# A change to a kernel

A Trainium2 kernel in raw Bass. Each change is traced through the code before it is run; then its result is given, and at the end why.

## The inputs

From the reference program:

~~~python
D_MODEL = 1024
BATCH = 1
SEQ = 256
DEPTH = 2
D_MIX = D_MODEL
MLA_HEADS = 4
MLA_NOPE = 128
MLA_ROPE = 64
MLA_V = 128
Q_LORA = 384
KV_LORA = 256
ROPE_BASE = 10000.0
Q_BLOCK = 128
MLA_W = MLA_HEADS * MLA_V
POOL_WINDOWS = (2, 4, 8, 16)
POOL_GROUPS = 4
POOL_CH = 64
POOL_W = POOL_GROUPS * POOL_CH
M_HEADS = 4
M_HEAD_DIM = 64
M_W = M_HEADS * M_HEAD_DIM
M_CONV = 4
M_CHUNK = 64
D_FF = 2816
FFN_CONV = 3
LN_EPS = 1e-5
RMS_EPS = 1e-6
ALPHA = (2 * DEPTH) ** 0.25
BETA = (8 * DEPTH) ** -0.25
IN_SIZES = (Q_LORA, KV_LORA, MLA_ROPE, POOL_W, M_W, M_W, M_W, M_HEADS, M_HEADS)
D_IN = Q_LORA + KV_LORA + MLA_ROPE + POOL_W + 3 * M_W + 2 * M_HEADS
CHUNK = 64
N_PREV_CHUNKS = 8
BAND = (N_PREV_CHUNKS + 1) * CHUNK
BAND_PAD = N_PREV_CHUNKS * CHUNK
D_CONV = D_MODEL // 2
D_ATT = D_MODEL - D_CONV
D_MIX_2 = D_CONV + D_ATT
HEAD_DIM = 64
N_HEADS = D_ATT // HEAD_DIM
CONV_WIDTH = 31
MAX_REL = 128
N_REL = 2 * MAX_REL + 1
D_IN_COLS = 2 * D_CONV + 3 * D_ATT
N_EXPERTS = 8
def setup_inputs(seed=0):
    out = dict(first_inputs(seed))
    for name, value in second_inputs(seed + 1).items():
        if name != "x":
            out[name + "_2"] = value
    return out
def setup_inputs(seed=0):
    import zlib
    import numpy as np
    out = dict(_drawn_inputs(seed))
    spreads = {}
    factors = {'g_qn': 8.0,
     'g_kvn': 8.0,
     's_pool': 8.0,
     'b_mconv': 8.0,
     'b_i': 8.0,
     'g_mh': 8.0,
     'b_fconv': 4.993,
     'norm_mix_g_2': 8.0,
     'norm_ffn_g_2': 3.49,
     'conv_b_2': 5.883,
     'conv_ln_g_2': 8.0,
     'conv_ln_b_2': 8.0,
     'q_norm_g_2': 8.0,
     'k_norm_g_2': 8.0,
     'moe_b_router_2': 31.698}
    for name, (base, spread) in spreads.items():
        noise = np.random.default_rng([zlib.crc32(name.encode()), seed]).standard_normal(out[name].shape)
        drawn = base * np.exp(spread * noise) if base else spread * noise
        out[name] = __import__('jax').numpy.asarray(drawn.astype(out[name].dtype))
    for name, factor in factors.items():
        out[name] = (out[name] * factor).astype(out[name].dtype)
    return out
~~~

## The kernel

This version passes the check below. Parts that the changes do not touch are left out, as marked.

~~~python
from contextlib import ExitStack
import concourse.bass as bass
import numpy as np
from concourse import mybir
F32 = mybir.dt.float32
F32R = mybir.dt.float32r
I32 = mybir.dt.int32
U32 = mybir.dt.uint32
ALU = mybir.AluOpType
ACT = mybir.ActivationFunctionType
AX_X = mybir.AxisListType.X
S = 256
D = 1024
DEPTH = 2
# ... lines 15 to 22 left out
NSLOT = 4
NHALF = 4
# ... lines 25 to 52 left out
    def up(self, *names):
        self.n += 1
        for name in names:
            self.value[name] = self.n
        return self.sem, 1
# ... lines 58 to 80 left out
    def wait_ge(self, sem, value):
        if value > self.seen.get(sem.name, 0):
            self.seen[sem.name] = value
            self.eng.wait_ge(sem, value)
class Norm:
    def __init__(self, name, src, kt, about, eps, ready, before, direct=2, sq="ACT"):
        self.name, self.src, self.kt, self.about, self.eps = name, src, kt, about, eps
        self.ready, self.before, self.direct, self.sq = ready, before, direct, sq
def build(nc, t, dense=False):
    with ExitStack() as ctx:
        def sb(name, shape, dt=F32):
            return ctx.enter_context(nc.sbuf_tensor(name, shape, dt))
# ... lines 93 to 101 left out
        RS = sb("RS", [128, 3, S])
        RSTD = sb("RSTD", [128, 3, S])
        assert nc.sbuf_base == hT_at + 4 * (3 * 2048 + 6 * S)
        cst_at = -(-nc.sbuf_base // 32) * 32
        cst = sb("cst", [128, CST_N])
        vec = sb("vec", [128, VEC_N])
        HH_at = -(-nc.sbuf_base // 32) * 32
        HH = sb("HH", [128, 8, S], F32R)
        HL = sb("HL", [128, 8, S], F32R)
        assert nc.sbuf_base == HH_at + 4 * 2 * 2048
        whi = sb("whi", [128, NHALF, HALF], F32R)
        wlo = sb("wlo", [128, NHALF, HALF], F32R)
# ... lines 114 to 122 stand in the diff
        small = sb("small", [128, 128])
        icnt = sb("icnt", [128, 1], I32)
        idx8 = sb("idx8", [128, 2, 8], U32)
        AREN = 14336
        base = -(-nc.sbuf_base // 32) * 32
        arena = sb("arena", [128, AREN])
        assert nc.sbuf_base == base + 4 * AREN
        def over(name, at, *shape):
            return nc.alloc_sbuf_tensor_at(name, [128, *shape], F32R, offset=base + 4 * at)
# ... lines 132 to 134 left out
        XG = [[over(f"xg{i}", 8192 + 2048 * i, 8, 2, 128) for i in range(2)],
              [nc.alloc_sbuf_tensor_at("xg_hh", [128, 8, 2, 128], F32R, offset=HH_at),
               nc.alloc_sbuf_tensor_at("xg_ht", [128, 8, 2, 128], F32R, offset=hT_at)]]
        PSEL = nc.alloc_sbuf_tensor_at("psel", [128, 2, NE, 128], F32R, offset=hT_at + 4 * 2048)
        YSL = nc.alloc_sbuf_tensor_at("ysl", [128, 1024], F32R, offset=hT_at + 4 * 4096)
        extra_at = [hT_at + 4 * (2 * 2048 + 1024), cst_at + 4 * (-(-CST_HEAD // 8) * 8)]
        assert 4 * (-(-CST_HEAD // 8) * 8 + 2048) <= 4 * CST_N
        EXTRA = [[nc.alloc_sbuf_tensor_at(f"extra_{x}{i}", [128, 1024], F32R, offset=at_ + 4096 * (x == "lo"))
                  for i, at_ in enumerate(extra_at)] for x in ("hi", "lo")]
        HSH = [over(f"hsh{i}", 12288 + 512 * i, 4, 128) for i in range(2)]
# ... lines 145 to 153 stand in the diff
        s_bias = [sem(f"bias_in_{i}") for i in range(DEPTH)]
        s_moe = sem("moe_lo")
        p_w, p_norm, p_lstm, p_mla, p_mod, p_att, p_rout = (
            Signal(sem(n)) for n in ("weights_used", "norm_sums", "lstm_products", "mla_products", "mod_sums",
                                     "att_products", "route_products"))
        a_hi, a_norm, a_proj, a_lstm, a_mla, a_mix, a_ffn, a_mod, a_att, a_rout = (
            Signal(sem(n)) for n in ("weights_hi", "norm_act", "proj_out", "lstm_act", "mla_act", "mix_hi", "ffn_act",
                                     "mod_act", "att_act", "route_act"))
        v_lo, v_norm, v_proj, v_lstm, v_mla, v_mix, v_res, v_ffn, v_mod, v_tap, v_att, v_rout, v_win = (
            Signal(sem(n)) for n in ("weights_lo", "norm_dve", "proj_dve", "lstm_dve", "mla_dve", "mix_lo", "residual",
                                     "ffn_dve", "mod_dve", "taps_dve", "att_dve", "route_dve", "windows"))
        g_pad, g_mod = (
# ... lines 166 to 178 left out
        def W(name, i=0, n=None):
            o, w = VEC[name]
            return vec[:, o + i:o + i + (n or 1)]
        ident, ones = C("ident"), C("ones")
# ... lines 183 to 201 left out
        def H(k, lo=0, hi=S):
            return HH[:, k, lo:hi], HL[:, k, lo:hi]
        chunks, CH = [], {}
# ... lines 205 to 253 left out
        def raw_tile(n):
            a, b = chunks[n][2]
            i = slot_of(n)
            one = ring_t[:, i, 0:a * b] if i < NSLOT else ring_2[:, i - NSLOT, 0:a * b]
            return one.rearrange("p (a b) -> p a b", a=a)
        loads, ARRIVED, HALVES, last_in = [0] * (NSLOT + 2), {}, {}, [None] * NHALF_MOE
        at = 0
        for n in range(len(chunks)):
# ... lines 262 to 267 left out
            for i in range(2):
                if by == "col":
                    part, kx, ky = raw[:, :, y // 2 * i:y // 2 * (i + 1)], x, y // 2
                else:
                    lo = (x + 1) // 2 * i
# ... lines 273 to 276 left out
                hi, lo_ = (x[:, h, 0:kx * ky] if h < NHALF else y[h - NHALF][:, 0:kx * ky]
                           for x, y in ((whi, EXTRA[0]), (wlo, EXTRA[1])))
                hi, lo_ = (x.rearrange("p (a b) -> p a b", a=kx) for x in (hi, lo_))
# ... lines 280 to 345 left out
        HTP = [[flat(x[i][:, :, :]).rearrange("p (i k s) -> p i k s", i=2, k=4) for x in (XGH, XGL)] for i in range(2)]
# ... lines 347 to 373 left out
        BANK = {}
        def pe_program(pe):
            freed, held, at = [[] for _ in range(8)], set(), [0]
            def take(*name, until):
                while at[0] % 8 in held:
                    at[0] += 1
                i = at[0] % 8
                at[0] += 1
                for signal, *end in freed[i]:
                    pe.wait_ge(*signal(*end))
                freed[i] = until
                BANK[name] = i
                return PS[i]
            def mm(out, lhsT, rhs, start, stop):
                return pe.matmul(out, lhsT, rhs, start=start, stop=stop, skip_group_check=True)
# ... lines 389 to 483 left out
            def spread(name, diag, until, waits):
                b = take(*name, until=until)
# ... lines 486 to 504 stand in the diff
            for k in range(8):
                norm_tile(N["ln0"], k)
            norm_finish(N["ln0"])
# ... lines 508 to 521 stand in the diff
                    for k in ks:
                        for i in range(2):
                            tm = mm(b[:, i:i + 1], SQ[:, k, 128 * i:128 * i + 128], ones[:, 0:1], i == 0 and k == ks[0],
                                    k == ks[-1])
# ... lines 526 to 533 stand in the diff
                bb = [take("v", l, i, until=[(a_lstm, "xv", l, i)]) for i in range(2)]
                for h_ in range(2):
                    w = half(n, h_)
                    for i in range(2):
                        for k in range(4):
# ... lines 539 to 546 stand in the diff
                for h_ in range(2):
                    w = half(n, h_)
                    for k in range(4):
# ... lines 550 to 557 stand in the diff
                    for g in range(2):
                        tm = pe.transpose(b[0:4, 256 * g + 128 * i:256 * g + 128 * i + 128], GT[:, i, 4 * g:4 * g + 4], ident)
# ... lines 560 to 577 left out
                for x in range(4):
                    if x % 2 == 0:
                        b = take("uk", l, x // 2, until=[(a_mla, "kn", l, x // 2)])
                    for k in range(2):
# ... lines 582 to 588 stand in the diff
                pe.wait_ge(*v_proj("rotated", l, "kr"))
                for u, (qt, heads) in enumerate(UNITS1):
                    kw = 512 // len(heads)
                    b = take("scores", l, u, until=[(v_mla, "masked", l, u)])
                    qs = slice(128 * qt, 128 * qt + 128)
                    for i, h in enumerate(heads):
                        o = b[:, kw * i:kw * i + kw]
                        mm(o, QN[:, h, qs], KN[:, h, 0:kw], True, False)
                        r = slice(32 * h, 32 * h + 32)
# ... lines 598 to 600 left out
                        elif u > 0:
# ... lines 602 to 657 left out
                for h in range(4):
                    b = take("pT", l, h, until=[(a_mla, "pt", l, h)])
                    for x, (u, p) in enumerate((at_of(UNITS1, S1, h, 0), at_of(UNITS1, S1, h, 1), at_of(UNITS1, S1, h, 1))):
                        pe.wait_ge(*v_mla("divided", l, u))
                        lo = 128 * (x == 2)
# ... lines 663 to 694 left out
            for l in range(DEPTH):
# ... lines 696 to 756 left out
                for h in range(8):
                    b = take("pT2", l, h, until=[(a_att, "pt", l, h)])
                    for x, (u, p) in enumerate((at_of(UNITS2, S2, h, 0), at_of(UNITS2, S2, h, 1), at_of(UNITS2, S2, h, 1))):
                        pe.wait_ge(*v_att("divided", l, u))
                        lo = 128 * (x == 2)
# ... lines 762 to 827 left out
            mm(b[:, 16:24], ones, msk[:, 1, :], False, True).then_inc(*p_rout.up(("counts",)))
# ... lines 829 to 835 left out
        def act_split(a, n, used=p_w, made=a_hi):
            a.wait_ge(*ARRIVED[n])
            for i in range(2):
                hi, _, part, before = HALVES[n, i]
                if before is not None:
                    a.wait_ge(*used("half", *before))
                a.activation(hi, part, ACT.Copy).then_inc(*made.up(("hi", n, i)))
        def act_program(a):
# ... lines 844 to 872 left out
            def affine(s, dst, gain, bias, then=False):
                a.wait_ge(s_vec, 16)
# ... lines 875 to 878 left out
                if not then:
                    for k in range(0, 8, 2):
# ... lines 881 to 900 stand in the diff
                a.activation(HH[:, k, :], src, ACT.Copy).then_inc(*a_mix.up(name))
# ... lines 902 to 908 stand in the diff
            norm_dev(N["ln0"])
            affine(N["ln0"], hT, lambda k: W("ln0_g", k), lambda k: W("ln0_b", k))
            for l in range(DEPTH):
                b = PS[BANK["w_in", l, 1]]
# ... lines 913 to 920 stand in the diff
                proj(("cqs1", l), SQ[:, 2, :], b[:, 0:S], ACT.Square)
# ... lines 922 to 936 stand in the diff
                    *a_mla.up(("dev_q", l)))
# ... lines 938 to 945 stand in the diff
                    a.wait_ge(*p_w("v", l, i, 1))
# ... lines 947 to 959 stand in the diff
                a.activation(ee, ee, ACT.Ln, bias=1.0).then_inc(*a_lstm.up(("ee", l)))
                for c in range(2):
                    a.wait_ge(*p_mla("uq", l, 2 * c + 1))
                    a.activation(QN[:, 2 * c:2 * c + 2, :], two(PS[BANK["uq", l, c]][:, :]), ACT.Copy).then_inc(
                        *a_mla.up(("qn", l, c)))
                for x in range(2):
                    a.wait_ge(*p_mla("uk", l, 2 * x + 1))
                    a.activation(KN[:, 2 * x:2 * x + 2, :], two(PS[BANK["uk", l, x]][:, :]), ACT.Copy).then_inc(
                        *a_mla.up(("kn", l, x)))
# ... lines 969 to 975 stand in the diff
                    for u in us:
                        nh = len(UNITS1[u][1])
# ... lines 978 to 984 left out
                for x, dst in enumerate((QM, KM)):
                    a.wait_ge(*p_lstm("qk", l, x))
                    a.activation(dst[:, :, :], two(PS[BANK["qk", l, x]][:, :]), ACT.Copy,
# ... lines 988 to 991 left out
                a.activation(acol, b[:, 0:8], ACT.Copy).then_inc(*a_lstm.up(("acol", l)))
# ... lines 993 to 1006 left out
                a.wait_ge(*p_w("w_in", l, 5, 1))
# ... lines 1008 to 1016 left out
                for i in range(2):
                    a.wait_ge(*p_mla("uv", l, i))
                    a.activation(Vm[:, i, :], PS[BANK["uv", l, i]][:, :], ACT.Copy).then_inc(*a_mla.up(("vm", l, i)))
                for h in range(4):
                    a.wait_ge(*p_mla("pT", l, h))
                    a.activation(PT1[:, h, :], PS[BANK["pT", l, h]][:, 0:384], ACT.Copy).then_inc(*a_mla.up(("pt", l, h)))
# ... lines 1023 to 1038 left out
                affine(N["ln1", l], hT, lambda k: W(f"ln1_g{l}", k), lambda k: W(f"ln1_b{l}", k))
                def middle(key, j):
                    a.wait_ge(*v_ffn("gated", *key, j))
                    a.activation(MIDH[:, j, :], GC[j % 3], ACT.Copy).then_inc(*a_ffn.up(("mid", *key, j)))
                for j in range(NJ):
                    two_ahead(CH["w_up", l, j])
                    gc, b = GC[j % 3], PS[BANK["w_up", l, j]]
                    if j >= 3:
                        a.wait_ge(*v_ffn("mid", "w_down", l, j - 3))
                    a.wait_ge(*p_w("w_up", l, j, 1))
                    a.activation(gc, b[:, S:512], ACT.Identity, bias=W(f"b_fconv{l}", j),
                                 scale=W(f"w_fconv{l}", 2 * NJ + j)).then_inc(*a_ffn.up(("tap", l, j)))
                    a.wait_ge(*v_ffn("conv", l, j))
# ... lines 1052 to 1064 stand in the diff
                if l == 0:
                    affine(N["ln2", 0], hT, lambda k: W("ln2_g0", k), lambda k: W("ln2_b0", k))
                else:
                    affine(N["ln2", 1], xT, lambda k: W("ln2_g1", k), lambda k: W("ln2_b1", k), then=True)
            def rms_modulated(which, l):
# ... lines 1070 to 1073 left out
                affine(s, hT, lambda k: amod[:, which, k:k + 1], lambda k: modT[:, l, sh + k:sh + k + 1],
                       then=(which, l) == (1, 1))
            for l in range(DEPTH):
# ... lines 1077 to 1084 left out
                def diagonals(m, lo, hi):
                    a.wait_ge(s_vec, 16)
                    a.wait_ge(*ready_h(("rms0", l), 7))
                    a.wait_ge(*p_w("w_in2", l, 0, 1))
                    for s in range(lo, hi):
                        a.activation(DG[m][s], ident, ACT.Copy, scale=W(f"conv_w{l}", 31 * m + 30 - s)).then_inc(
                            *a_att.up(("diag", l, m, s)))
                def convolved(m):
                    a.wait_ge(*p_att("taps", l, m))
                    a.activation(CA[:, m, :], PS[BANK["taps", l, m]][:, 0:S], ACT.Identity, bias=W(f"conv_b{l}", m)).then_inc(
# ... lines 1095 to 1103 left out
                def turned(x):
                    for i in range(2):
                        a.wait_ge(*p_att("qkT", l, x, i))
                        a.activation(QK[x][:, :, 128 * i:128 * i + 128],
                                     PS[BANK["qkT", l, x, i]][:, :].rearrange("p (c s) -> p c s", c=4), ACT.Copy,
                                     scale=W(f"{'qk'[x]}n_g{l}")).then_inc(*a_att.up(("qk", l, x, i)))
# ... lines 1110 to 1141 left out
                for i in range(2):
                    a.wait_ge(*p_w("rows", l, 2, i, 1, 1))
                    a.activation(V2[:, i, :], PS[BANK["rows", l, 2, i]][:, :], ACT.Copy).then_inc(*a_att.up(("v", l, i)))
                for h in range(8):
                    a.wait_ge(*p_att("pT2", l, h))
                    a.activation(PT2[:, h, :], PS[BANK["pT2", l, h]][:, 0:384], ACT.Copy).then_inc(*a_att.up(("pt", l, h)))
# ... lines 1148 to 1155 left out
                for j in range(2):
                    for m in (2 * j, 2 * j + 1):
                        a.wait_ge(*v_norm(s.name, "nrm", m))
                        a.activation(XC[:, m, :], XC[:, m, :], ACT.Silu, bias=W(f"cln_b{l}", m),
                                     scale=W(f"cln_g{l}", m)).then_inc(*a_norm.up((s.name, "silu", m)))
# ... lines 1161 to 1172 left out
                def middle2(j):
                    a.wait_ge(*v_ffn("gated", "ffn_down", j))
                    a.activation(MIDH[:, j, :], GC[j % 3], ACT.Copy).then_inc(*a_ffn.up(("mid", "ffn_down", j)))
                for j in range(NJ):
# ... lines 1177 to 1179 left out
                    a.wait_ge(*p_w("ffn_gu", j, 1))
                    a.activation(GC[j % 3], PS[BANK["ffn_gu", j]][:, S:512], ACT.Silu).then_inc(
# ... lines 1182 to 1194 stand in the diff
            for i in range(2):
                for g in range(2):
                    a.wait_ge(*p_rout("hn", i, g))
                    a.activation(HNH[:, i, 512 * g:512 * g + 512], PS[BANK["hn", i, g]][:, :], ACT.Copy).then_inc(
                        *a_rout.up(("hn", i, g)))
        def dve_split(v, n, made=a_hi, done=v_lo):
            for i in range(2):
                hi, lo, part, _ = HALVES[n, i]
                v.wait_ge(*made("hi", n, i))
                v.tensor_tensor(lo, part, hi.bitcast(F32), ALU.subtract).then_inc(*done.up(("lo", n, i)))
        def dve_program(v):
# ... lines 1206 to 1214 left out
            def norm_add(s, i, k):
# ... lines 1216 to 1220 left out
                else:
                    v.wait_ge(*v_norm(s.name, "acc", i, k - 1))
                v.wait_ge(*(squared(s, k) if i else v_norm(s.name, "xc", k)))
                v.tensor_tensor(RSTD[:, 1 + i, :], x[:, 0, :] if k == 1 else RSTD[:, 1 + i, :], x[:, k, :], ALU.add).then_inc(
                    *v_norm.up((s.name, "acc", i, k)))
            def norm_tile(s, k):
                src = s.src
                v.wait_ge(*s.ready(k))
                if s.about:
                    v.wait_ge(*p_norm(s.name, "pilot"))
                    v.tensor_tensor(XC[:, k, :], src[:, k, :], PS[BANK[s.name, "pilot"]][:, 0:S], ALU.subtract).then_inc(
# ... lines 1232 to 1242 left out
            def norm_finish(s):
                js = [(2 * j, 2 * j + 2) for j in range(s.kt // 2)]
                src = s.src
                b = PS[BANK[s.name, "sums"]]
                def centred(j):
                    lo, hi = js[j]
                    v.wait_ge(*p_norm(s.name, "mean"))
                    v.scalar_tensor_tensor(XC[:, lo:hi, :], bc(PS[BANK[s.name, "mean"]][:, 0:S], 2), -1.0 / s.kt, XC[:, lo:hi, :], ALU.mult,
                                           ALU.add).then_inc(*v_norm.up((s.name, "cen", j)))
                if s.about:
# ... lines 1253 to 1255 left out
                    v.scalar_tensor_tensor(RSTD[:, 0, :], b[:, 0:S], 1.0 / s.kt, RS[:, 0, :], ALU.mult, ALU.subtract).then_inc(
# ... lines 1257 to 1261 left out
                for j, (lo, hi) in enumerate(js):
# ... lines 1263 to 1266 left out
                    for ks in ((lo,), (hi - 1,)) if j == 0 else (range(lo, hi),):
                        k = slice(ks[0], ks[-1] + 1)
                        v.tensor_tensor(XC[:, k, :], src[:, k, :], bc(RSTD[:, 0, :], len(ks)), ALU.mult).then_inc(
                            *v_norm.up(*((s.name, "nrm", x) for x in ks)))
            def low_parts(s):
                for k in range(0, 8, 2):
                    v.wait_ge(*a_norm(s.name, "hh", k + 1))
# ... lines 1274 to 1307 stand in the diff
                v.wait_ge(*a_mix(*name))
                v.tensor_tensor(HL[:, k, :], src, HH[:, k, :].bitcast(F32), ALU.subtract).then_inc(*v_mix.up(name))
            def rotated(l, b, dst, key, before):
# ... lines 1311 to 1317 left out
                v.tensor_tensor(dst[:, 0, :], T5[:, 0, 0:S], T5[:, 1, S:512], ALU.subtract).then_inc(*v_proj.up(("rot0", l, key)))
                v.tensor_tensor(dst[:, 1, :], T5[:, 0, S:512], T5[:, 1, 0:S], ALU.add).then_inc(*v_proj.up(("rotated", l, key)))
            def softmax(l, u, S_u, b, nh, scale, bias, stat, products, made, exps):
# ... lines 1321 to 1323 left out
                v.scalar_tensor_tensor(s3, b[:, :].rearrange("p (h k) -> p h k", h=nh), scale, bias, ALU.mult, ALU.add).then_inc(
# ... lines 1325 to 1336 left out
            mod = modulation()
            for k in range(8):
                norm_tile(N["ln0"], k)
            split(CH["w_in", 0, 2])
# ... lines 1341 to 1354 stand in the diff
                v.wait_ge(*v_mla("inv_q", l))
                diagonal(inv4[:, 0:2], RS[:, 1, :]).then_inc(*v_mla.up(("diag", l, 0)))
# ... lines 1357 to 1361 left out
                v.wait_ge(s_vec, 16)
                v.wait_ge(*p_mla("q1", l))
                for k in range(3):
                    v.scalar_tensor_tensor(cq[:, k, :], cq[:, k, :], W(f"g_qn{l}", k), PS[BANK["q1", l]][:, 0:S], ALU.mult,
# ... lines 1366 to 1384 stand in the diff
                v.tensor_scalar(fp, b[0:4, S:512], W(f"b_f{l}")[0:4], None, ALU.add).then_inc(*v_lstm.up(("fp", l)))
                v.wait_ge(*v_lstm("fp", l))
                v.scalar_tensor_tensor(nab, fp, -1.0, fp, ALU.mult, ALU.min).then_inc(*v_lstm.up(("nab", l)))
                v.wait_ge(*a_lstm("ee", l))
                v.scalar_tensor_tensor(lf, fp, 0.0, ee, ALU.min, ALU.subtract).then_inc(*v_lstm.up(("lf", l)))
                v.wait_ge(*v_lstm("lf", l))
                v.tensor_tensor_scan(Bc, ones[0:4, 0:1].broadcast_to([4, S]), lf, 0.0, ALU.mult, ALU.add).then_inc(
                    *v_lstm.up(("B", l)))
                v.wait_ge(*v_lstm("B", l))
                v.tensor_tensor(aa, li, Bc, ALU.subtract).then_inc(*v_lstm.up(("a", l)))
# ... lines 1395 to 1397 left out
                v.tensor_tensor(fp, Bc, MM, ALU.add).then_inc(*v_lstm.up(("m", l)))
# ... lines 1399 to 1403 left out
                v.tensor_tensor(P1[:, :, 16:272], XP[:, :, 16:272], XP[:, :, 15:271], ALU.add).then_inc(*v_win.up(("w1", l)))
                v.wait_ge(*v_win("w1", l))
                v.tensor_tensor(P2[:, :, 16:272], P1[:, :, 16:272], P1[:, :, 14:270], ALU.add).then_inc(*v_win.up(("w2", l)))
                v.wait_ge(*v_win("w2", l))
                v.tensor_tensor(P3[:, 1, 16:272], P2[:, 1, 16:272], P2[:, 1, 12:268], ALU.add).then_inc(*v_win.up(("w3", l)))
                v.wait_ge(*v_win("w3", l))
                v.tensor_tensor(P2[64:128, 1, 16:272], P3[64:128, 1, 16:272], P3[64:128, 1, 8:264], ALU.add).then_inc(
# ... lines 1411 to 1420 left out
                v.tensor_tensor(P1[:, :, 16:272], P1[:, :, 16:272], XP[:, :, 16:272], ALU.subtract).then_inc(*v_win.up(("py", l)))
                split(CH["w_in", l, 5])
                v.wait_ge(*a_proj("xqk", l))
                for m in range(2):
                    v.tensor_scalar(CV[:, m, :], XQK[:, m, :], W(f"w_mconv{l}", 6 + m), W(f"b_mconv{l}", m), ALU.mult,
                                    ALU.add).then_inc(*v_lstm.up(("tap", l, 0, m)))
                for s in range(1, 4):
                    for m in range(2):
                        v.wait_ge(*v_lstm("tap", l, s - 1, m))
# ... lines 1430 to 1436 stand in the diff
                    kw = 512 // nh
                    mask = causal[:, 256 - kw:256].unsqueeze(1).broadcast_to([128, nh, kw])
# ... lines 1439 to 1443 left out
                for h in range(4):
                    b = PS[BANK["selh", l, h]]
                    v.wait_ge(*p_lstm("selh", l, h))
                    v.tensor_tensor(EX[:, h, 0:S], b[:, 0:S], future, ALU.add).then_inc(*v_lstm.up(("ex0", l, h)))
                    v.tensor_tensor(EX[:, h, S:384], b[:, 128:S], future[:, 0:128], ALU.add).then_inc(*v_lstm.up(("ex1", l, h)))
# ... lines 1449 to 1472 left out
                v.tensor_tensor(HM, HM, each(tot), ALU.subtract).then_inc(*v_lstm.up(("centred", l)))
# ... lines 1474 to 1490 left out
                for c in range(4):
                    ahead(CH["w_out", l, c])
                    for m in range(2):
                        n = 2 * c + m
                        v.wait_ge(*p_w("w_out", l, c, m))
                        v.scalar_tensor_tensor(xT[:, n, :], hT[:, n, :], ALPHA, PS[BANK["w_out", l, c, m]][:, 0:S], ALU.mult,
                                               ALU.add).then_inc(*v_res.up(("out", l, n)))
# ... lines 1498 to 1552 left out
            for l in range(DEPTH):
                rms_modulated(0, l)
                gates_done = set()
                def taps(*tiles):
                    at = [0] * len(tiles)
# ... lines 1558 to 1666 left out
            def low_of_rows(i):
                for g in range(2):
                    h = slice(512 * g, 512 * g + 512)
                    v.wait_ge(*a_rout("hn", i, g))
                    v.tensor_tensor(HNL[:, i, h], PS[BANK["hn", i, g]][:, :], HNH[:, i, h].bitcast(F32), ALU.subtract).then_inc(
                        *v_rout.up(("hnl", i, g)))
            v.wait_ge(*p_w("router",))
            v.tensor_tensor(lg, PS[BANK["router",]][:, 0:16].rearrange("p (i e) -> p i e", i=2),
                            W("brout", 0, 8).unsqueeze(1).broadcast_to([128, 2, 8]), ALU.add).then_inc(*v_rout.up(("lg",)))
# ... lines 1676 to 1680 left out
            v.tensor_tensor(dif, mx8[:, :, 1], mx8[:, :, 0], ALU.subtract).then_inc(*v_rout.up(("dif",)))
# ... lines 1682 to 1684 left out
            v.tensor_scalar(wden, ex, 1.0, None, ALU.add).then_inc(*v_rout.up(("den",)))
# ... lines 1686 to 1689 left out
            for i in range(2):
# ... lines 1691 to 1699 left out
                v.scalar_tensor_tensor(cmb[:, i, :], msk[:, i, :], w0[:, i:i + 1], oh1, ALU.mult, ALU.add).then_inc(
                    *v_rout.up(("cmb", i)))
                v.wait_ge(*v_rout("cmb", i))
                v.tensor_tensor(msk[:, i, :], msk[:, i, :], oh, ALU.add).then_inc(*v_rout.up(("msk", i)))
# ... lines 1704 to 1706 left out
            v.scalar_tensor_tensor(pos, b[:, 0:16].rearrange("p (i e) -> p i e", i=2), 1.0, msk, ALU.add, ALU.mult).then_inc(
                *v_rout.up(("pos1",)))
            v.wait_ge(*v_rout("pos1"))
            v.tensor_scalar(pos, pos, -1.0, None, ALU.add).then_inc(*v_rout.up(("pos",)))
            v.reduce_max(cmx, b[:, 16:24], AX_X).then_inc(*v_rout.up(("cmx",)))
            v.wait_ge(*v_rout("cmx"))
            v.tensor_copy(icnt[:, :], cmx).then_inc(*v_rout.up(("count",)))
# ... lines 1714 to 1720 stand in the diff
                    g.memset(p, 1.0 if p is not None and len(p.shape) == 4 else 0.0).then_inc(*g_pad.up(("pads", l)))
            for l in range(DEPTH):
# ... lines 1723 to 1725 left out
        def sp_program(sp):
            for s, lo in ((s_x, 0), (s_x2, 4)):
                sp.dma_start(xT[:, lo:lo + 4, :], t["xT"][:, lo:lo + 4, :]).then_inc(s, 16)
            def modulation():
                for n in range(96):
                    if n >= 2:
                        sp.wait_ge(*v_mod("acc", n - 2))
# ... lines 1733 to 1751 stand in the diff
                if j < 0:
                    if n >= NSLOT:
                        sp.wait_ge(*raw_read(n - NSLOT))
                elif j >= 8:
                    sp.wait_ge(s_moe, 2 * (j - 8) + 2)
                elif j >= 6:
                    sp.wait_ge(*lo_made(n - 6, 1))
                elif j < NSLOT:
                    sp.wait_ge(*raw_read(n - NSLOT))
# ... lines 1761 to 1767 stand in the diff
        def in_use(used):
            return lambda *name: (p_w if name[1] < first_moe else used)(*name)
        def stage(n):
            at = first_moe + 6 * n - (2 if n > 0 else 0)
            up = 2 if n < len(seq) else 0
            return {"gate": range(at, at + up), "up": range(at + up, at + 2 * up),
                    "down": range(at + 2 * up, at + 2 * up + (2 if n > 0 else 0))}
        steps = range(len(seq) + 1)
        END = NFB - 1
        def pe_routed(pe, tail):
            misc = [0, [list(tail[6]), list(tail[7])]]
            tail = list(tail)
            def take(*name, until):
                i = misc[0] % 2
                misc[0] += 1
                for signal, *end in misc[1][i]:
                    pe.wait_ge(*signal(*end))
                misc[1][i] = until
                BANK[name] = 6 + i
                return PS[6 + i]
            def mm(out, lhsT, rhs, start, stop):
                return pe.matmul(out, lhsT, rhs, start=start, stop=stop, skip_group_check=True)
# ... lines 1790 to 1793 left out
            def half(n, i):
                pe.wait_ge(*(lo_made if n < first_moe + 2 else lambda *x: moe_lo["r"]("lo", *x))(n, i))
                return HALVES[n, i][0:2]
            def gather(p, g, x, bank=None):
# ... lines 1798 to 1808 left out
                for k in range(2):
                    for i in range(2):
                        at = 128 * (2 * g + k)
# ... lines 1812 to 1944 left out
        def dve_routed(v):
# ... lines 1946 to 1979 left out
            for n in steps:
# ... lines 1981 to 1984 left out
                if n > 0:
                    hi, lo = (flat(x[(n - 1) % 2][:, :, :]) for x in (HSH, HSL))
# ... lines 1987 to 2106 left out
        def dve_everywhere(v):
# ... lines 2108 to 2115 left out
            for n in steps:
                if n < len(seq):
# ... lines 2118 to 2120 left out
                    for i in range(2):
# ... lines 2122 to 2124 left out
                        hi, lo = (z[:, i, :, :].rearrange("p k s -> p (k s)") for z in HTP[n % 2])
# ... lines 2126 to 2284 left out
    up = x["w_up"].reshape(DEPTH, D, 2, NJ, 128).transpose(0, 1, 3, 2, 4).reshape(DEPTH, D, 2 * FF)
# ... lines 2286 to 2337 left out
~~~

## The check

Each version is built for the chip and then run in the instruction-level simulator with its race detector on. The run must end, and the outputs must be finite and agree with the reference within bounds. A version can fail by a data race, a semaphore race, a deadlock, NaN or inf, wrong values, a read of memory that it has not written, or a refusal by the build. The simulator fills memory that was never written with NaN and refuses most reads of bytes that still belong to an earlier tile.

## Change 1, to the kernel above

~~~diff
--- before.py
+++ after.py
@@ -114,9 +114,8 @@
         side_at = -(-nc.sbuf_base // 32) * 32
         side = sb("side", [128, 3072])
         assert nc.sbuf_base == side_at + 4 * 3072
-        acc_hi = sb("acc_hi", [128, 1024], F32R)
+        side_2 = sb("side_2", [128, 1024])
         assert nc.sbuf_base == side_at + 4 * 4096
-        one_r = sb("one_r", [128, 2], F32R)
         modT = sb("modT", [128, DEPTH, 48])
         amod = sb("amod", [128, 2, 8])
         cact = sb("cact", [128, 8])
@@ -145,9 +144,8 @@
         HSL = [over(f"hsl{i}", 13312 + 512 * i, 4, 128) for i in range(2)]
         PS = [ctx.enter_context(nc.psum_tensor(f"bank{i}", [128, 512], F32)) for i in range(8)]
         ring_2 = nc.alloc_sbuf_tensor_at("ring_2", [128, 2, 2048], F32, offset=side_at)
-        acc_lo = nc.alloc_sbuf_tensor_at("acc_lo", [128, 1024], F32R, offset=side_at + 4 * 2048)
         side_in = [side[:, 1024 * i:1024 * i + 1024] for i in range(2)]
-        side_acc = side[:, 2048:3072]
+        side_acc = [side[:, 2048:3072], side_2[:, :]]
         s_slot = [sem(f"slot_{i}") for i in range(NSLOT + 2)]
         s_side = [sem(f"ada_in_{i}") for i in range(2)]
         s_cst, s_cst2, s_vec, s_x, s_x2, s_out = (sem(n) for n in ("cst_in", "cst2_in", "vec_in", "x_in", "x2_in", "out_stored"))
@@ -486,19 +484,17 @@
                 pe.wait_ge(*waits)
                 mm(b[:, 0:S], ones, diag, True, True).then_inc(*p_mla.up(name))
             def modulation():
-                yield
+                for _ in range(10):
+                    yield
                 for l in range(DEPTH):
                     for g in range(6):
-                        for _ in range(10):
+                        b = take("mod", l, g, until=[(v_mod, "mod", l, g)])
+                        pe.wait_ge(*v_mod("acc", 8 * (6 * l + g) + 7))
+                        for j in range(8):
+                            tm = mm(b[:, j:j + 1], side_acc[g % 2][:, 128 * j:128 * j + 128], ones[:, 0:1], True, True)
+                        tm.then_inc(*p_mod.up(("mod", l, g)))
+                        for _ in range(8):
                             yield
-                        b = take("mod", l, g, until=[(v_mod, "mod", l, g)])
-                        pe.wait_ge(*v_mod("lo", l, g))
-                        for j in range(8):
-                            js = slice(128 * j, 128 * j + 128)
-                            mm(b[:, 2 * j:2 * j + 2], acc_hi[:, js], one_r[:, :], True, False)
-                            tm = mm(b[:, 2 * j:2 * j + 2], acc_lo[:, js], one_r[:, :], False, True)
-                        tm.then_inc(*p_mod.up(("mod", l, g)))
-                        yield
                 while True:
                     yield
             mod = modulation()
@@ -508,14 +504,8 @@
             for l in range(DEPTH):
                 src = IN[l]
                 pair_whole(("w_in", l, 1), [(a_proj, "cqs0", l)])
-                for _ in range(2):
-                    next(mod)
                 pair(("w_in", l, 2), src, [(a_proj, "xp1", l)])
-                for _ in range(2):
-                    next(mod)
                 pair(("w_in", l, 3), src, [(a_proj, "ckvs", l)])
-                for _ in range(2):
-                    next(mod)
                 def sums(name, squares, ks, until):
                     b = take(*name, until=until)
                     pe.wait_ge(*squares)
@@ -526,8 +516,6 @@
                     tm.then_inc(*p_mla.up(name))
                 sums(("q_sums", l), a_proj("cqs1", l), (0, 1, 2), [(a_mla, "dev_q", l)])
                 pair(("w_in", l, 4), src, [(v_proj, "rot", l, "kr")])
-                for _ in range(2):
-                    next(mod)
                 sums(("kv_sums", l), a_proj("ckvs", l), (4, 5), [(a_mla, "dev_kv", l)])
                 spread(("q1", l), RS[:, 1, :], [(v_mla, "cq", l)], v_mla("diag", l, 0))
                 n = CH["w_v", l]
@@ -539,8 +527,6 @@
                             kk = 4 * h_ + k
                             tm = mm3(bb[i][:, 0:264], H(kk, 128 * i, 128 * i + 128), [x[:, k, :] for x in w], kk == 0, kk == 7)
                         tm.then_inc(*p_w.up(("v", l, i, h_), *([("half", n, h_)] if i else [])))
-                for _ in range(2):
-                    next(mod)
                 spread(("q2", l), RS[:, 2, :], [(v_mla, "ckv", l)], v_mla("diag", l, 1))
                 b = take("w_xp", l, until=[(a_proj, "xp0", l)])
                 n = CH["w_xp", l]
@@ -550,8 +536,6 @@
                         kk = 4 * h_ + k
                         tm = mm3(b[:, 0:S], [x[:, k, :] for x in w], H(kk), kk == 0, kk == 7)
                     tm.then_inc(*p_w.up(("half", n, h_), ("w_xp", l, h_)))
-                for _ in range(2):
-                    next(mod)
                 b = take("gates", l, until=[(v_lstm, "fp", l)])
                 for i in range(2):
                     pe.wait_ge(*a_lstm("gt", l, i))
@@ -582,7 +566,6 @@
                         tm = mm(b[:, S * (x % 2):S * (x % 2) + S], w[:, k, 128 * x:128 * x + 128], ckv[:, k, :], k == 0, k == 1)
                     tm.then_inc(*p_mla.up(("uk", l, x), ("raw", n)))
                 pair(("w_in", l, 0), src, [(a_proj, "xqk", l)])
-                next(mod)
                 gate = pair_by_tiles(("w_in", l, 5), src, [(a_proj, "xo", l)])
                 pe.wait_ge(*a_mla("qn", l, 1))
                 pe.wait_ge(*a_mla("kn", l, 1))
@@ -881,20 +864,6 @@
                         a.wait_ge(*a_norm(s.name, "dst", k + 1))
                         a.activation(HH[:, k:k + 2, :], dst[:, k:k + 2, :], ACT.Copy).then_inc(
                             *a_norm.up((s.name, "hh", k), (s.name, "hh", k + 1)))
-            def modulation():
-                a.wait_ge(s_vec, 16)
-                a.activation(cact[:, :], W("c", 0, 8), ACT.Silu).then_inc(*a_mod.up(("cact",)))
-                yield
-                for l in range(DEPTH):
-                    for g in range(6):
-                        for _ in range(7):
-                            yield
-                        a.wait_ge(*v_mod("acc", 8 * (6 * l + g) + 7))
-                        a.activation(acc_hi[:, :], side_acc, ACT.Copy).then_inc(*a_mod.up(("hi", l, g)))
-                        for _ in range(4):
-                            yield
-                while True:
-                    yield
             def proj(name, dst, b, func=ACT.Copy, scale=1.0):
                 a.activation(dst, b, func, scale=scale).then_inc(*a_proj.up(name))
             def hi_of_mix(k, src, name):
@@ -902,7 +871,6 @@
             a.dma_start(cst[:, 0:CST_HEAD], t["cst"][:, 0:CST_HEAD]).then_inc(s_cst, 16)
             a.dma_start(vec[:, :], t["vec"]).then_inc(s_vec, 16)
             a.dma_start(cst[:, CST_HEAD:], t["cst"][:, CST_HEAD:]).then_inc(s_cst2, 16)
-            mod = modulation()
             for k in range(8):
                 norm_tile(N["ln0"], k)
             split(CH["w_in", 0, 2])
@@ -913,8 +881,6 @@
                 a.wait_ge(*p_w("w_in", l, 1, 1))
                 proj(("cq0", l), cq[:, 0:2, :], two(b[:, :]))
                 proj(("cqs0", l), SQ[:, 0:2, :], two(b[:, :]), ACT.Square)
-                for _ in range(2):
-                    next(mod)
                 split(CH["w_in", l, 3])
                 b = PS[BANK["w_in", l, 2]]
                 a.wait_ge(*p_w("w_in", l, 2, 1))
@@ -922,15 +888,11 @@
                 proj(("cq1", l), cq[:, 2, :], b[:, 0:S])
                 a.wait_ge(*g_pad("pads", l))
                 proj(("xp1", l), XP[:, 1, 16:272], b[:, S:512])
-                for _ in range(2):
-                    next(mod)
                 split(CH["w_in", l, 4])
                 b = PS[BANK["w_in", l, 3]]
                 a.wait_ge(*p_w("w_in", l, 3, 1))
                 proj(("ckvs", l), SQ[:, 4:6, :], two(b[:, :]), ACT.Square)
                 proj(("ckv", l), ckv[:, :, :], two(b[:, :]))
-                for _ in range(2):
-                    next(mod)
                 split(CH["w_v", l])
                 a.wait_ge(*p_mla("q_sums", l))
                 a.activation(dev4[:, 0:2], PS[BANK["q_sums", l]][:, 0:2], ACT.Sqrt, bias=C("eps6"), scale=1.0 / 384).then_inc(
@@ -938,8 +900,6 @@
                 a.wait_ge(*p_mla("kv_sums", l))
                 a.activation(dev4[:, 2:4], PS[BANK["kv_sums", l]][:, 0:2], ACT.Sqrt, bias=C("eps6"), scale=1.0 / 256).then_inc(
                     *a_mla.up(("dev_kv", l)))
-                for _ in range(2):
-                    next(mod)
                 split(CH["w_xp", l])
                 for i in range(2):
                     b = PS[BANK["v", l, i]]
@@ -947,13 +907,9 @@
                     a.activation(GT[:, i, :], b[:, 256:264], ACT.Copy).then_inc(*a_lstm.up(("gt", l, i)))
                     a.activation(XV[:, i, :, 0:64], b[:, 0:256].rearrange("p (h d) -> p h d", h=4), ACT.Copy).then_inc(
                         *a_lstm.up(("xv", l, i)))
-                for _ in range(2):
-                    next(mod)
                 split(CH["w_in", l, 0])
                 a.wait_ge(*p_w("w_xp", l, 1))
                 proj(("xp0", l), XP[:, 0, 16:272], PS[BANK["w_xp", l]][:, 0:S])
-                for _ in range(2):
-                    next(mod)
                 a.wait_ge(*v_lstm("nab", l))
                 a.activation(ee, nab, ACT.Exp).then_inc(*a_lstm.up(("ee0", l)))
                 a.wait_ge(*a_lstm("ee0", l))
@@ -969,7 +925,6 @@
                 split(CH["w_in", l, 5])
                 a.wait_ge(*p_w("w_in", l, 0, 1))
                 proj(("xqk", l), XQK, two(PS[BANK["w_in", l, 0]][:, :]))
-                next(mod)
                 a.wait_ge(*v_lstm("conv", l))
                 a.activation(CV[:, :, :], CV[:, :, :], ACT.Silu).then_inc(*a_lstm.up(("silu", l)))
                 def soften(us):
@@ -1052,13 +1007,13 @@
                     a.activation(gc, gc, ACT.Silu).then_inc(*a_ffn.up(("silu", "w_down", l, j)))
                     if j > 0:
                         middle(("w_down", l), j - 1)
-                    next(mod)
+                    elif l == 0:
+                        a.wait_ge(s_vec, 16)
+                        a.activation(cact[:, :], W("c", 0, 8), ACT.Silu).then_inc(*a_mod.up(("cact",)))
                 middle(("w_down", l), NJ - 1)
                 for m in range(8):
                     for c in range(2):
                         two_ahead(CH["w_down", l, m, c])
-                        if m < 7:
-                            next(mod)
                     for k in () if m == 0 else (0, 1) if m == 1 else (m,):
                         norm_tile(N["ln2", l], k)
                 norm_dev(N["ln2", l])
@@ -1182,13 +1137,10 @@
                         *a_ffn.up(("silu", "ffn_down", j)))
                     if j > 0:
                         middle2(j - 1)
-                    next(mod)
                 middle2(NJ - 1)
                 for m in range(8):
                     for c in range(2):
                         two_ahead(CH["ffn_down", m, c])
-                        if m < 7:
-                            next(mod)
                     norm_tile(N["rms0", 1], m)
             a.wait_ge(*v_rout("dif"))
             a.activation(ex, dif, ACT.Exp).then_inc(*a_rout.up(("ex",)))
@@ -1274,34 +1226,30 @@
                     v.tensor_tensor(HL[:, k:k + 2, :], hT[:, k:k + 2, :], HH[:, k:k + 2, :].bitcast(F32), ALU.subtract).then_inc(
                         *v_norm.up((s.name, "hl", k), (s.name, "hl", k + 1)))
             def modulation():
+                def add(l, g):
+                    v.wait_ge(*p_mod("mod", l, g))
+                    v.wait_ge(s_vec, 16)
+                    v.tensor_tensor(modT[:, l, 8 * g:8 * g + 8], PS[BANK["mod", l, g]][:, 0:8], W(f"b_ada{l}", 8 * g, 8),
+                                    ALU.add).then_inc(*v_mod.up(("mod", l, g)))
                 yield
-                for l in range(DEPTH):
-                    for g in range(6):
-                        for k in range(8):
-                            n = 8 * (6 * l + g) + k
-                            v.wait_ge(s_side[n % 2], 16 * (n // 2 + 1))
-                            if k == 0:
-                                v.wait_ge(*a_mod("cact"))
-                                if n:
-                                    v.wait_ge(*p_mod("mod", *divmod(6 * l + g - 1, 6)))
-                                v.tensor_scalar(side_acc, side_in[n % 2], cact[:, 0:1], None, ALU.mult).then_inc(
-                                    *v_mod.up(("acc", n)))
-                            else:
-                                v.wait_ge(*v_mod("acc", n - 1))
-                                v.scalar_tensor_tensor(side_acc, side_in[n % 2], cact[:, k:k + 1], side_acc, ALU.mult,
-                                                       ALU.add).then_inc(*v_mod.up(("acc", n)))
-                            yield
-                        v.wait_ge(*a_mod("hi", l, g))
-                        v.tensor_tensor(acc_lo[:, :], side_acc, acc_hi[:, :].bitcast(F32), ALU.subtract).then_inc(
-                            *v_mod.up(("lo", l, g)))
-                        yield
-                        yield
-                        v.wait_ge(*p_mod("mod", l, g))
-                        v.wait_ge(s_vec, 16)
-                        v.tensor_tensor(modT[:, l, 8 * g:8 * g + 8],
-                                        PS[BANK["mod", l, g]][:, 0:16].rearrange("p (j u) -> p j u", u=2)[:, :, 0],
-                                        W(f"b_ada{l}", 8 * g, 8), ALU.add).then_inc(*v_mod.up(("mod", l, g)))
-                        yield
+                for n in range(96):
+                    k, at = n % 8, side_acc[n // 8 % 2]
+                    v.wait_ge(s_side[n % 2], 16 * (n // 2 + 1))
+                    if k == 0:
+                        v.wait_ge(*a_mod("cact"))
+                        if n >= 16:
+                            v.wait_ge(*p_mod("mod", *divmod(n // 8 - 2, 6)))
+                        v.tensor_scalar(at, side_in[n % 2], cact[:, 0:1], None, ALU.mult).then_inc(*v_mod.up(("acc", n)))
+                    else:
+                        v.wait_ge(*v_mod("acc", n - 1))
+                        v.scalar_tensor_tensor(at, side_in[n % 2], cact[:, k:k + 1], at, ALU.mult, ALU.add).then_inc(
+                            *v_mod.up(("acc", n)))
+                    if k == 4 and n > 8:
+                        add(*divmod(n // 8 - 1, 6))
+                    yield
+                for _ in range(4):
+                    yield
+                add(DEPTH - 1, 5)
                 while True:
                     yield
             def low_of_mix(k, src, name):
@@ -1341,14 +1289,8 @@
             norm_finish(N["ln0"])
             low_parts(N["ln0"])
             for l in range(DEPTH):
-                for _ in range(2):
-                    next(mod)
                 split(CH["w_in", l, 3])
-                for _ in range(2):
-                    next(mod)
                 split(CH["w_in", l, 4])
-                for _ in range(2):
-                    next(mod)
                 split(CH["w_v", l])
                 v.wait_ge(*a_mla("dev_q", l))
                 v.reciprocal(inv4[:, 0:2], dev4[:, 0:2]).then_inc(*v_mla.up(("inv_q", l)))
@@ -1366,19 +1308,13 @@
                                            ALU.mult).then_inc(*v_mla.up(("cq", l)))
                 v.wait_ge(*p_w("w_in", l, 4, 1))
                 rotated(l, PS[BANK["w_in", l, 4]], KR, "kr", None)
-                for _ in range(2):
-                    next(mod)
                 split(CH["w_xp", l])
                 v.wait_ge(*a_proj("ckv", l))
                 v.wait_ge(*p_mla("q2", l))
                 for k in range(2):
                     v.scalar_tensor_tensor(ckv[:, k, :], ckv[:, k, :], W(f"g_kvn{l}", k), PS[BANK["q2", l]][:, 0:S], ALU.mult,
                                            ALU.mult).then_inc(*v_mla.up(("ckv", l)))
-                for _ in range(2):
-                    next(mod)
                 split(CH["w_in", l, 0])
-                for _ in range(2):
-                    next(mod)
                 b = PS[BANK["gates", l]]
                 v.wait_ge(*p_lstm("gates", l))
                 v.tensor_scalar(li, b[0:4, 0:S], W(f"b_i{l}")[0:4], None, ALU.add).then_inc(*v_lstm.up(("li", l)))
@@ -1430,7 +1366,6 @@
                         v.scalar_tensor_tensor(CV[:, m, s:S], XQK[:, m, 0:S - s], W(f"w_mconv{l}", 2 * (3 - s) + m),
                                                CV[:, m, s:S], ALU.mult, ALU.add).then_inc(
                             *v_lstm.up(("tap", l, s, m), ("conv", l)))
-                next(mod)
                 ends, causal = [], C("causal")
                 for u, (qt, heads) in enumerate(UNITS1):
                     nh = len(heads)
@@ -1714,7 +1649,6 @@
             low_of_rows(1)
         def pool_program(g):
             g.wait_ge(s_cst, 16)
-            g.tensor_copy(one_r[:, :], ones[:, 0:2]).then_inc(*g_mod.up(("one",)))
             for l in range(DEPTH):
                 g.wait_ge(*ready_h(IN[l], 7))
                 for p in (XV[:, :, :, 64:65], XP[:, :, 0:16], P1[:, :, 0:16], P2[:, :, 0:16], P3[:, :, 0:16]):
@@ -1733,19 +1667,14 @@
                     sp.dma_start(side_in[n % 2], t["w_ada"][n // 48, n // 8 % 6, n % 8]).then_inc(s_side[n % 2], 16)
                     if n > 0:
                         yield
-                    if n % 8 == 1:
-                        for _ in range(3 if n > 8 else 1):
-                            yield
                 while True:
                     yield
             def steps_behind(key):
                 if key[0] in ("w_up", "ffn_gu"):
-                    return key[-1] > 1
+                    return key[-1] > 1 and (key[0] != "w_up" or key[-2:] != (0, 2))
                 if key[0] in ("w_down", "ffn_down"):
                     return 1
-                if key[0] == "w_in":
-                    return (0, 0, 2, 2, 2, 1)[key[2]] if key[2] else 2
-                return 2 if key[0] in ("w_v", "w_xp") else 0
+                return 0
             mod = modulation()
             for n, (_, src, (a, b), _) in enumerate(chunks):
                 j = n - first_moe
@@ -1761,7 +1690,7 @@
                 else:
                     sp.wait_ge(*v_mod("mod", 1, 5))
                 sp.dma_start(raw_tile(n), src.rearrange("p (a b) -> p a b", a=a)).then_inc(s_slot[slot_of(n)], 16)
-                if n == NSLOT - 1:
+                if n == CH["w_out", 0, 3]:
                     next(mod)
                 for _ in range(steps_behind(chunks[n - NSLOT][0]) if NSLOT <= n < first_moe else 0):
                     next(mod)
~~~

### Trace

1. Hunks in order.
 - Buffers: `acc_hi` becomes fp32 `side_2` of the same 4096 bytes; `one_r` and `acc_lo` go; `side_acc` becomes a list of two.
 - PE `modulation`: 10 yields, then per group a take, one wait on `v_mod("acc", ...)`, 8 fp32 matmuls into columns 0..7, and 8 yields.
 - PE front of each layer: 13 `next(mod)` calls go (six pairs and one single).
 - ACT: its `modulation` goes, with 13 front calls and those of the FFN loops; `cact` moves to `j == 0` of layer 0's `w_up`.
 - DVE `modulation`: alternating accumulators, with the add of the previous group at `k == 4`; 13 front calls go.
 - Pool: the `one_r` copy goes.
 - SP: the extra yields go, `steps_behind` shrinks, and the first `next(mod)` moves to `w_out` 0,3.

2. Space and names. `side_2` starts at `side_at + 4*3072` and ends at 4096 words, as the kept assertion demands. `side_acc[0]` is words 2048..3071 and `side_acc[1]` is 3072..4095. DVE writes each with `tensor_scalar` at k = 0 before any read. Growth is negative, so no space sum is needed.

3. Are the new matmuls legal? The operands are fp32 SBUF, `side_acc` [128,128] as lhsT and `ones[:, 0:1]` as rhs; the `sums` code uses the same moving column. The output is one PSUM column per j. With start True each matmul clears the bank's written-bits and overwrites its own column. Per the Trainium skill's PSUM page, a clear touches bits and not data, so columns 0..6 survive the later clears. All are single-matmul groups, so no sum is lost. Closed.

4. Accumulator reuse. DVE picks `side_acc[n // 8 % 2]` and PE picks `side_acc[g % 2]`; the group number is 6l+g and 6 is even, so the two agree. At n = 16 DVE waits for `p_mod("mod", 0, 0)`, at n = 56 for (0,5), at n = 88 for (1,3). PE waits for acc 7, 15, ..., 95. The write-after-read and the read-after-write are both closed by these waits.

5. Side loads. SP call 1 issues n = 0 and 1; call c issues n = c after `v_mod("acc", c - 2)`. That wait covers the previous reader of `side_in[c % 2]`. The semaphore target `16 * (n // 2 + 1)` cannot be met early, since load n+2 of the same semaphore follows acc n. Closed.

6. `cact`. ACT writes it in layer 0's `j == 0`, after the `w_up` conv of j = 0. DVE's call 1 only yields; call 2 performs acc 0 and waits for `a_mod("cact")`. If call 1 falls at j = 0 and call 2 at j = 1, DVE has issued conv 0 first. No cycle there.

7. How many calls does each engine make per layer? The DVE and PE calls inside the FFN loops are in left-out lines. Two printed counts bear on them. ACT's removed calls are one per j, NJ = 22, and two per m for m < 7, 14: 36. The old SP schedule gives `w_up` with j > 1, 20, plus `w_down`, 16: 36. The front agrees too: 13 on PE, ACT and DVE, and on SP 2+0+2+2+2+1 for `w_in` plus 2 and 2, also 13. So 36 per FFN on every engine is what the printed lines imply. After the change layer 0 holds calls 1..36, layer 1 holds 37..72 and the later FFN holds 73..108.

8. SP against DVE. In layer 0 `w_up` j = 3 gives SP call 2, j = 21 call 20, and `w_down` index q call 21+q, ending at 36. DVE at call c performs acc c-2 and needs SP call c-2. At `w_down` q it makes call 23+q and needs SP call 21+q, tied to the read of the same chunk q, which is split ahead. In layer 1, j gives DVE call 37+j and needs SP call 35+j, tied for j > 1 to `w_up` (1,j). Aligned, no cycle seen.

9. PE against DVE. PE consumes 10 yields and runs group G at call 11+8G: 11, 19, 27, 35, 43, 51, 59, 67, ..., 99. Its wait is for acc 8G+7, made at DVE call 8G+9, two calls earlier. That wait is harmless. DVE performs `add` of group G at n = 8(G+1)+4, which is call 8G+14: 14, 22, 30, 38, 46, 54, 62, 70, ..., and the last, after the four extra yields, at 102. So the add runs three calls after the matmuls. Formerly both were at call 12+11G: PE's first yield, ten yields, then the matmuls; DVE's first yield, eight accs, lo, one yield, then the add.

10. Does any pair straddle a layer's end? With boundaries at 36, 72 and 108: G = 2 is 27 and 30, inside; G = 3 is 35 and 38, outside. G = 7 is 67 and 70, inside; G = 11 is 99 and 102, inside. Group 3's matmuls are issued by PE in layer 0's `w_down` (call 35 is m = 6, c = 0). DVE's `add(0, 3)` comes at call 38, which is j = 1 of layer 1's `w_up`, because the 13 front calls that could have advanced it in between are gone.

11. Does anything need that add in between? PE took a bank with `take("mod", l, g, until=[(v_mod, "mod", l, g)])`. `take` rotates over the banks and runs `pe.wait_ge(*signal(*end))` on the old holder's list; with eight banks the same one returns after at most eight further takes. Layer 1 takes `w_in` 1, 2, 3, `q_sums`, `w_in` 4, `kv_sums`, `q1`, two for `v`, `q2`, `w_xp` and `gates` before any FFN. So within layer 1's front PE waits for `v_mod("mod", 0, 3)`.

12. Can DVE reach call 38 without PE? Before it, DVE's stream holds waits such as `p_mla("q1", 1)`, `p_mla("q2", 1)`, `p_lstm("gates", 1)` and `p_w("w_out", 1, c, m)`, all produced by PE after the blocked take. The Trainium skill's TensorE page states that matmuls start and complete in program order, and its PSUM page that VectorE's queue is strict FIFO, so neither stream can step around the wait. PE waits for DVE's add, and DVE waits for PE's products ahead of it.

13. Remaining places. `ring_2` loads wait for `v_mod("mod", 1, 5)`, which follows every modulation matmul and covers `side_2`. Layer 0's shifts through group 5 land at call 54, and layer 1's at call 102 of 108. Whether a left-out line still waits for the removed `one` signal is not printed.

14. Weighing. Data ordering on the accumulators, loads and PSUM columns closes. The fault met first is the cycle over group 3's bank, which holds on every schedule if the left-out DVE and PE loops make the 36 calls that the SP and ACT counts imply. The forecast is that execution stops in layer 1's front, PE waiting for the bank of group 3.

Verdict before the run: it deadlocks (chance of passing: 17 in 100).

### Result

The version deadlocked.

~~~text
DeadlockException: Deadlock detected!
simulate(): machine quiescent with 11 timeline(s) still parked — deadlock:
  Core 0: ACT waits for PE, PE waits for DVE, DVE waits for ACT.
  The program has branches, so an instruction said to be still to come may never run.
  Core 0: ACT is stuck at I-24961 (Activation, kernel.py:898): mla_products (Sem120) is 33 and must be >= 34. PE I-3961 (Matmult, kernel.py:386) would add 1, but comes 6 instructions after I-3955, where PE is stuck; 32 more instructions would add to it.
  Core 0: PE is stuck at I-3955 (EventSemaphore, just before kernel.py:386): mod_dve (Sem142) is 38 and must be >= 41. DVE I-31310 (TensorScalarPtr, kernel.py:1245) would add 1, but comes 171 instructions after I-31012, where DVE is stuck; 69 more instructions would add to it.
  Core 0: DVE is stuck at I-31012 (Reciprocal, kernel.py:1296): mla_act (Sem128) is 20 and must be >= 21. ACT I-24961 (Activation, kernel.py:898) would add 1, but ACT is stuck at it; 19 more instructions would add to it.
  Core 0:
~~~

## Trying a fix

Steps 10 to 12 found it. PE's 38 is 35 `acc` signals plus three adds; 41 adds `acc` 35, `acc` 36 and group 3's add. That add, at call 38 under `k == 4`, must come by call 36; `k == 2` does that.

~~~diff
--- before.py
+++ after.py
@@ -1245,5 +1245,5 @@
                         v.scalar_tensor_tensor(at, side_in[n % 2], cact[:, k:k + 1], at, ALU.mult, ALU.add).then_inc(
                             *v_mod.up(("acc", n)))
-                    if k == 4 and n > 8:
+                    if k == 2 and n > 8:
                         add(*divmod(n // 8 - 1, 6))
                     yield
~~~

Adds now fall at call 8G+12 against matmuls at 8G+11: 35 and 36, 67 and 68, and 99 with the unchanged tail at 102. None straddles 36, 72 or 108. DVE waits one call behind PE, where the old schedule had both at the same call, so a new cycle is unlikely. The main risks are the unprinted positions of the calls and a fault later in the run that the deadlock hid. Chance of passing: 87 in 100.

The patched version passed the check.

The pass confirms that issuing group 3's add at call 36, behind its take at 35, removes the cycle; the patched version was not run on a chip. The patch cures the fault. It gives up two of the three calls between matmuls and add, so DVE may wait for PE earlier. "must come by call 36" holds only while the take stays in layer 0: 12 first yields on PE would put it at 37, before the add at 38, which was not run.

## Why change 1 failed

The deciding rule is in the code: `take` waits on the old holder's `until` list, so the engine that releases a bank must issue the release ahead of any wait that needs, directly or through another engine, work behind the next take of that bank. Before the change, the matmuls and the add shared a call, so no layer's end could fall between them. With in-order queues, as the Trainium skill's PSUM page describes, a chip would hang too.

The trace in hindsight. Steps 10 to 12 decided it. Step 7 rested on left-out DVE and PE loops; the value 38 agrees with 36 DVE calls, and PE's target of 41 agrees with group 3's bank having been taken. Step 11 left the blocked take open among several; the message points to a take in front of the `q_sums` products, likely that of `q_sums` itself: the signal comes six instructions after the stuck wait, and `sums` issues three times two matmuls there. Step 12 left out the link through ACT, which the message supplies. Step 13's doubt about the removed `one` signal closes, since the patched version passed with that removal in place.

To carry over. When interleaved generators lose some of their step calls, recount for each engine the call at which a PSUM bank is taken and the call at which its release is issued. If a stretch without calls separates the two and the bank rotation comes round in it, check that the releasing engine meets no wait there that needs, directly or through another engine, work behind the next take of that bank.
